# A change to a kernel

A Trainium2 kernel in raw Bass. Each change is traced through the code before it is run; then its result is given, and at the end why.

## The inputs

From the reference program:

~~~python
D_MODEL = 1024
BATCH = 1
SEQ = 128
DEPTH = 4
DEC_BATCH = 1
DEC_SEQ = 128
PAST_LEN = 128
GRID_W = 64
N_MIXERS = 3
N_DN = (DEPTH + 2) // 3
N_SC = (DEPTH + 1) // 3
N_NA = DEPTH // 3
N_DENSE = (DEPTH + 1) // 2
N_MOE = DEPTH // 2
DN_DK = 128
DN_DV = 128
DN_HEADS = D_MODEL // DN_DK
DN_CONV = 3
DN_CHUNK = 64
SC_CONV = 3
NA_HD = 64
NA_HEADS = D_MODEL // NA_HD
WIN_H = 8
WIN_W = 16
NA_QB = WIN_W
NA_KB = 2 * WIN_W
D_FF = 2816
N_EXPERTS = 8
TOP_K = 2
D_FF_EXPERT = 1408
EPS = 1e-6
NEG_INF = -1e30
kernel_name = "hybrid_diffusion_trunk_step"
~~~

The reference program's inputs, by name, type and shape:

~~~text
x_prompt: float32 [1, 128, 1024]
x_sample: float32 [1, 128, 1024]
state_dn: float32 [1, 2, 2, 8, 128, 128]
cache_na_k: float32 [1, 1, 16, 128, 64]
cache_na_v: float32 [1, 1, 16, 128, 64]
c: float32 [1, 1024]
c_ctx: float32 [1024]
ada_w: float32 [4, 1024, 6144]
ada_b: float32 [4, 6144]
norm_mix: float32 [4, 1024]
norm_ffn: float32 [4, 1024]
dn_w_in: float32 [2, 1024, 4096]
dn_w_ab: float32 [2, 1024, 32]
dn_conv: float32 [2, 3, 3072]
dn_a_log: float32 [2, 2, 8]
dn_dt_bias: float32 [2, 2, 8]
dn_norm: float32 [2, 128]
dn_w_out: float32 [2, 1024, 1024]
sc_w_in: float32 [1, 1024, 3072]
sc_conv: float32 [1, 3, 1024]
sc_w_out: float32 [1, 1024, 1024]
na_w_qkv: float32 [1, 1024, 3072]
na_q_norm: float32 [1, 64]
na_k_norm: float32 [1, 64]
na_rpb: float32 [1, 16, 15, 31]
na_w_out: float32 [1, 1024, 1024]
ff_w_gu: float32 [2, 1024, 5632]
ff_w_down: float32 [2, 2816, 1024]
moe_router: float32 [2, 1024, 8]
moe_w_gu: float32 [2, 8, 1024, 2816]
moe_w_down: float32 [2, 8, 1408, 1024]
~~~

## The kernel

This version passes the check below. Parts that the changes do not touch are left out, as marked.

~~~python
from contextlib import ExitStack
import numpy as np
import concourse.bass as bass
from concourse import mybir
ALU = mybir.AluOpType
ACT = mybir.ActivationFunctionType
AX = mybir.AxisListType
F32 = mybir.dt.float32
P = 128
DM = 1024
KC = DM // P
T = 128
NT = 2 * T
DEPTH = 4
H = 8
NH = 16
HD = 64
DFF, DFE, NE, TOP_K = 2816, 1408, 8, 2
N_PAR = 12 + 8 + 3 + 4 + 2
GRID_W, WIN_H, WIN_W = 64, 8, 16
EPS = 1e-6
NEG = -1e30
SLOTS = 11
# ... lines 24 to 32 stand in the diff
    i = np.arange(P)[:, None]
    j = np.arange(P)[None, :]
    c[:, C_ID:C_ID + P] = i == j
    c[:, C_ONE:C_ONE + P] = 1
    c[:, C_TF:C_TF + P] = i <= j
    c[:, C_TB:C_TB + P] = i >= j
    c[:, C_BLK:C_BLK + P] = (i // HD) == (j // HD)
# ... lines 40 to 50 stand in the diff
    def __init__(self):
        self.first, self.slot, self.before, self.arrived = [], [], [], []
        self.scratch, self.scratch_before, self.moe_slot, self.moe_before = {}, {}, {}, {}
        holder, landed, ptr, held, k = [None] * SLOTS, [0] * SLOTS, 0, [], 0
        def add(n, dmas):
            nonlocal ptr
            for _ in range(n):
                while ptr in held:
                    ptr = (ptr + 1) % SLOTS
                landed[ptr] += 16 * dmas
# ... lines 61 to 65 left out
        for l in range(DEPTH):
            f = {}
            if KIND[l] != "sc":
                s0 = ptr if ptr + SCR <= SLOTS else 0
                held = list(range(s0, s0 + SCR))
                self.scratch[l] = s0
# ... lines 72 to 74 left out
            for name, n, d in (("ada", 16, 1), ("in", {"dn": 16, "sc": 12, "na": 12}[KIND[l]], 1), ("out", 4, 1)):
                f[name] = len(self.slot)
                add(n, d)
            if KIND[l] != "sc":
                for s in held:
                    holder[s] = ("scratch", k)
# ... lines 81 to 83 left out
            if l % 2 == 0:
                add(SLOTS * (DFF // DFE), 3)
# ... lines 86 to 91 left out
PLAN = Plan()
DN_LAYERS = [l for l in range(DEPTH) if KIND[l] == "dn"]
def trunk(nc, a, outs):
    y_p, y_s, new_dn, new_k, new_v = outs
    with ExitStack() as ctx:
        def sb(name, shape):
            return ctx.enter_context(nc.sbuf_tensor(name, shape, F32))
        def sem(name):
            return ctx.enter_context(nc.semaphore(name))
        ring = sb("ring", [P, SLOTS, SLOT])
        xT = sb("xT", [P, KC, NT])
        hT = sb("hT", [P, KC, NT])
        cst = sb("cst", [P, NCONST])
# ... lines 105 to 108 left out
        eps = sb("eps", [P, 1])
        rstd = sb("rstd", [P, NT])
        work = sb("work", [P, 10240])
        wab = sb("wab", [P, KC, 32])
        rout = sb("rout", [P, KC, NE])
        arow = sb("arow", [P, 32])
        sm = sb("sm", [P, 24, 32])
        ps = ctx.enter_context(nc.psum_tensor("ps", [P, 8, 512], F32))
        rpad = nc.dram_tensor("rpb_rows", (NH * 3, GRID_W * 127), F32, kind="Internal").ap()
        ident = cst[:, C_ID:C_ID + P]
# ... lines 119 to 129 stand in the diff
            v = work[:, off:off + n]
            if len(dims) == 1:
                return v
            names = "abcd"[:len(dims)]
            return v.rearrange("p (%s) -> p %s" % (" ".join(names), " ".join(names)),
                               **dict(zip(names, dims)))
        def scratch(l, off, *dims):
            s0 = PLAN.scratch[l]
            v = ring[:, s0:s0 + SCR, :].rearrange("p s n -> p (s n)")[:, off:off + int(np.prod(dims))]
            assert off + int(np.prod(dims)) <= SCR * SLOT
            if len(dims) == 1:
                return v
            names = "abcd"[:len(dims)]
            return v.rearrange("p (%s) -> p %s" % (" ".join(names), " ".join(names)),
                               **dict(zip(names, dims)))
        mixT = wk(0, KC, NT)
# ... lines 146 to 148 left out
        gate_s = wk(W1, 3, NT)
        act_s = wk(W1 + 768, 3, NT)
# ... lines 151 to 153 left out
        y_sum = wk(3072, KC, NT)
        y_e = wk(5120, DM)
        G_sel, G_cmb = wk(6144, 2, P), wk(6400, 2, P)
        S_cmb = wk(6656, NT)
        mg_s, ma_s, ma_T = wk(6912, 2, P), wk(7168, 2, P), wk(7424, 2, P)
        iota = wk(7680, P)
        slotv, combv = wk(7808, 2, 2 * NE + 1), wk(7842, 2, 2 * NE + 1)
        rk = wk(7876, 2, 2, NE * NE).rearrange("p a b (e f) -> p a b e f", e=NE)
        rounds = wk(8132, 1).bitcast(mybir.dt.int32)
        sc_b, sc_c = wk(W1, 2, 2, NT), wk(W1 + 1024, 2, 2, NT)
        sc_cu = wk(W2, 2, 2, 2, 130)
        sc_y = wk(W3, 2, 2, NT)
        qT, kT, zT = wk(W1, KC, NT), wk(W2, KC, NT), wk(W3, KC, NT)
        vtok = wk(W4, H, 2, P)
        ktok = hT[:, 0:4, :].rearrange("p a b -> p (a b)").rearrange("p (h n) -> p h n", h=H)
        na_bias = wk(W3, NH, P)
        na_vtok = wk(W4, 2, DM)
        rpb_sb = wk(W4, 127)
        slot_in = [sem(f"slot_in{i}") for i in range(SLOTS)]
        consts_in, x_in, par_in = sem("consts_in"), sem("x_in"), sem("par_in")
        small_in = sem("small_in")
        s0_in, ctx_in, rpb_in, rpb_rows, bias_in = (sem("s0_in"), sem("ctx_in"), sem("rpb_in"),
                                                    sem("rpb_rows"), sem("bias_in"))
        state_out = [sem("state_out0"), sem("state_out1")]
        kv_out, y_out = sem("kv_out"), sem("y_out")
        unit_done = sem("unit_done")
# ... lines 180 to 198 stand in the diff
        moe = {n: sem(f"m_{n}") for n in
             ("p_gu", "p_tr", "p_down", "p_sc", "p_st", "p_ga", "p_ht", "p_rt",
              "a_silu", "a_at", "a_y", "a_s", "a_xg", "a_ht", "a_lg",
              "d_act", "d_y", "d_sc", "d_gc", "d_g", "d_xg", "d_ht", "d_sel", "d_np", "d_lg")}
        ctx.enter_context(nc.allow_non_contiguous_dma("weight panels and small parameters"))
        IN_UNITS = {"dn": 16, "sc": 12, "na": 12}
        PJ0 = {0: 0, 1: 16, 2: 24, 3: 36}
        SL0 = {0: 0, 3: 12}
        L20 = {0: 0, 2: 12, 3: 20}
        VT0, KT0 = {0: 0, 2: 4, 3: 8}, {0: 0, 2: 2, 3: 4}
        MIX0 = {0: 0, 1: 4, 3: 8}
        SMALL = {0: 48, 1: 64, 3: 112}
        FFN0 = {0: 0, 2: 22}
        FB = [0, 1, 7]
# ... lines 213 to 220 stand in the diff
            n = int(np.prod(dims))
            v = sm[:, i, 0:n]
            if len(dims) == 1:
                return v
            names = "abcd"[:len(dims)]
# ... lines 226 to 237 stand in the diff
        def R0(l, p): return scratch(l, 8192 + 256 * p, 2, P)
        def VS(l, p): return scratch(l, 8704 + 256 * p, 2, P)
        def CB(l, b): return scratch(l, 520 * b, 2, 2, 130)
        def CY(l, b): return scratch(l, 1040 + 512 * b, 2, NT)
        def SQ(l, b): return scratch(l, (7168 if KIND[l] == "na" else 2560) + 512 * b, 512)
        def RS(l, b): return scratch(l, (8192 if KIND[l] == "na" else 3584) + 512 * b, 512)
        def SS(p): return scratch(2, 4096 + 768 * p, 2, 384)
        def PT(p): return scratch(2, 5632 + 768 * p, 2, 384)
        kctok, vctx, kctxT = scratch(2, 0, NH * HD), scratch(2, 1024, NH, HD), scratch(2, 2048, KC, P)
        ktok_na = scratch(2, 3072, NH * HD)
# ... lines 248 to 251 left out
        def _(sp):
            sp.dma_start(cst[:], a["consts"]).then_inc(consts_in, 16)
# ... lines 254 to 272 left out
            def panel(n, w, n0, width):
                slot_free(n)
                dst = ring[:, PLAN.slot[n], 0:KC * width].rearrange("p (k n) -> p k n", k=KC)
                sp.dma_start(dst, w[:, n0:n0 + width].rearrange("(k p) n -> p k n", p=P)) \
# ... lines 277 to 336 left out
        def _(po):
            def rows(k, r0, src):
                po.dma_start(prow[r0:r0 + src.shape[0], k, 0:src.shape[1]], src).then_inc(par_in, 16)
# ... lines 340 to 349 left out
            for half in range(2):
                for r, nm in enumerate(("na_q_norm", "na_k_norm")):
                    po.dma_start(prow[r:r + 1, 6, half * HD:(half + 1) * HD], a[nm]).then_inc(par_in, 16)
# ... lines 353 to 360 left out
            def dn_states(l):
# ... lines 362 to 367 left out
                for h in range(H):
                    po.wait_ge(a_o, H * i + h + 1)
# ... lines 370 to 378 left out
            po.dma_start(rpad.rearrange("r (c u) -> r c u", u=127),
                         rpb_sb[0:48, None, :].to_broadcast([48, GRID_W, 127])).then_inc(rpb_rows, 16)
# ... lines 381 to 385 left out
            for r in range(2):
                for r2 in range(2):
                    src = bass.AP(rpad.tensor, (r2 - r + 1) * GRID_W * 127 + 63,
                                  [[126, GRID_W], [3 * GRID_W * 127, NH], [1, GRID_W]])
                    po.dma_start(na_bias[r * GRID_W:(r + 1) * GRID_W, :, r2 * GRID_W:(r2 + 1) * GRID_W],
                                 src).then_inc(bias_in, 16)
# ... lines 392 to 404 left out
            for out in state_out:
                po.wait_ge(out, 8 * H * len(DN_LAYERS))
        @block.tensor
        def _(pe):
            def mm(out, lhsT, rhs, start=True, stop=True, **kw):
                return pe.matmul(out, lhsT, rhs, start=start, stop=stop, **kw)
# ... lines 411 to 474 left out
            def sums(l, w, src_bank, mat):
# ... lines 476 to 478 left out
                mm(ps[:, src_bank, :], mat, SQ(l, w % 2)).then_inc(p_l2, 1)
            def deltanet(l):
# ... lines 481 to 487 left out
                for g in range(2):
                    for k in range(KC):
                        mm(ps[:, 6, 32 * g:32 * g + 32], hT[:, k, g * P:(g + 1) * P], wab[:, k, :],
                           k == 0, k == KC - 1)
                mm(ps[:, 6, 64:96], ones[0:1, :], arow[0:1, :]).then_inc(p_ab, 1)
                pe.wait_ge(a_sl, SL0[l] + 12)
                for m in range(4):
                    if m >= 2:
                        pe.wait_ge(d_vt, VT0[l] + m - 1)
                    for c in range(4):
                        h, g = 2 * m + c // 2, c % 2
                        ins = pe.transpose(ps[:, 4 + m % 2, c * P:(c + 1) * P],
                                           mixT[:, h, g * P:(g + 1) * P], ident)
# ... lines 501 to 505 left out
                for m in range(2):
                    for c in range(4):
                        ins = pe.transpose(ps[:, 4 + m, c * P:(c + 1) * P], kT[:, 4 * m + c, 0:P], ident)
                    ins.then_inc(p_kt, 1)
                pe.wait_ge(d_gate, 3 * i + 2)
                for d in range(2):
                    mm(ps[:, 7, 16 * d:16 * d + 16], tri[d], sv(G_, 32)[:, 16 * d:16 * d + 16])
                mm(ps[:, 7, 32:64], ones, sv(G_, 32)).then_inc(p_ab, 1)
                pe.wait_ge(s0_in, 32 * (i + 1))
                pe.wait_ge(d_kt, KT0[l] + 2)
                def combos():
                    for d in range(2):
                        for g in range(2):
                            yield 2 * d + g, d, g
                def cols(b, c):
                    return ps[:, b, c * P:(c + 1) * P]
                def s_kk(h, p, hd, X, Y, Z):
                    if hd % H < 2:
                        pe.wait_ge(d_gate, 3 * i + 3)
                    if h >= 2:
                        pe.wait_ge(a_o, hd - 1)
                    for c, d, g in combos():
                        k = (2 * d + g) * H + h
                        mm(cols(X, c), sv(G_, 32)[:, k:k + 1].to_broadcast([P, P]), tri[d])
                    for g in range(2):
                        q, kk = qT[:, h, g * P:(g + 1) * P], kT[:, h, g * P:(g + 1) * P]
                        mm(cols(Y, g), kk, kk)
                        mm(cols(Y, 2 + g), kk, q)
# ... lines 534 to 581 stand in the diff
                    for g in range(2):
                        terms = [(MM(l, p)[:, 2 * d + g, :], QD(l, p)[:, 2 * d + g, :]) for d in range(2)]
                        if g == 1:
                            terms += [(S0(l)[:, d, h, :], QE(l, p)[:, d, :]) for d in range(2)]
                        for t, (x, y) in enumerate(terms):
                            mm(cols(Y, g), x, y, t == 0, t == len(terms) - 1)
# ... lines 588 to 596 stand in the diff
                        for p in range(2):
                            step(h0 + p, p, H * i + h0 + p, 2 + 2 * p, 3 + 2 * p, 6 + p)
                for m in range(4):
                    sums(l, 8 + m, 2 + m % 2, ones)
                pe.wait_ge(d_mix, MIX0[l] + 4)
            def shortconv(l):
                u = PLAN.first[l]["in"]
                for n in range(12):
                    j, part = n // 3, n % 3
                    if n >= 2:
# ... lines 607 to 613 left out
            def attention(l):
# ... lines 615 to 620 left out
                for m in range(2):
                    for c in range(4):
                        ins = pe.transpose(ps[:, 6 + m, c * P:(c + 1) * P],
                                           kctok[:, (4 * m + c) * P:(4 * m + c + 1) * P], ident)
                    ins.then_inc(p_ct, 1)
                pe.wait_ge(a_pj, PJ0[l] + 12)
                for m in range(4):
                    if m >= 2:
                        pe.wait_ge(d_vt, VT0[l] + m - 1)
                    for c in range(4):
                        ch, g = 4 * (m % 2) + c, m // 2
                        ins = pe.transpose(ps[:, 4 + m % 2, c * P:(c + 1) * P],
                                           mixT[:, ch, g * P:(g + 1) * P], ident)
# ... lines 634 to 638 left out
                for m in range(2):
                    for c in range(4):
                        ins = pe.transpose(ps[:, 4 + m, c * P:(c + 1) * P], kT[:, 4 * m + c, 0:P], ident)
# ... lines 642 to 684 left out
            def experts(l):
# ... lines 686 to 706 left out
                mm(ps[:, 3, P:2 * P], ones, tri[0]).then_inc(moe["p_rt"], 1)
# ... lines 708 to 733 left out
                def turn(q, j, first):
# ... lines 735 to 737 left out
                    pe.transpose(ps[:, 6 + j % 2, 0:P], ma_s[:, j % 2, :], ident).then_inc(moe["p_tr"], 1)
                def down(q, j, first):
                    pe.wait_ge(moe["a_at"], q * SLOTS + (j + 1))
                    if j == 0 and not first:
                        pe.wait_ge(moe["a_y"], q)
                        pe.wait_ge(moe["d_y"], q)
# ... lines 744 to 748 left out
                def scatter(q, m):
                    if m == 0:
                        pe.wait_ge(moe["a_y"], q + 1)
                        pe.wait_ge(moe["d_y"], q + 1)
# ... lines 753 to 790 left out
                last = pe.snap(q0 + n_more)
# ... lines 792 to 848 left out
        def _(act):
            chained = [0]
            def link(ins):
                chained[0] += 1
                ins.then_inc(a_chain, 1)
                act.wait_ge(a_chain, chained[0])
            def f(out, in_, fn, **kw):
                return act.activation(out, in_, fn, **kw)
            act.wait_ge(d_pro, 6)
            f(csil[:].rearrange("p g k -> p (g k)"), par[:, 8, 0:16], ACT.Silu).then_inc(a_pro, 1)
            def norm(s):
                for half in range(2):
                    if s > 0:
                        act.wait_ge(d_x, 4 * s - 2 + 2 * half)
                    else:
                        act.wait_ge(d_pro, 6)
                    f(hT[:, 4 * half:4 * half + 4, :], xT[:, 4 * half:4 * half + 4, :], ACT.Square).then_inc(a_sq, 1)
                act.wait_ge(p_ss, s + 1)
                link(f(rstd[:], ps[:, 7, 0:NT], ACT.Ln, scale=1.0 / DM, bias=eps[:, 0:1]))
                f(rstd[:], rstd[:], ACT.Exp, scale=-0.5).then_inc(a_rs, 1)
                l, m = s // 2, s % 2
                for k in range(KC):
                    act.wait_ge(d_h, 8 * s + k + 1)
                    f(hT[:, k, P:NT], mixT[:, k, P:NT], ACT.Identity, scale=gsc[:, m, k, 1:2],
                      bias=mod[:, 24 * m + k, 1:2]).then_inc(a_h, 1)
            def group(l, w, src, scale):
                f(SQ(l, w % 2), src, ACT.Square).then_inc(a_l2sq, 1)
            def groups(l, srcs, w0, scale, ready):
                n = len(srcs)
                for w in range(0, n + 2, 2):
                    if w < n:
                        for v in (w, w + 1):
# ... lines 881 to 883 left out
                            group(l, w0 + v, srcs[v], scale)
                    if w >= 2:
                        both = (w0 + w - 2, w0 + w - 1)
                        for v in both:
# ... lines 888 to 890 left out
                            f(RS(l, v % 2), ps[:, 2 + v % 2, :], ACT.Ln, scale=scale, bias=eps[:, 0:1]) \
                                .then_inc(a_l2n, 1)
                        for v in both:
                            act.wait_ge(a_l2n, L20[l] + v + 1)
                            f(RS(l, v % 2), RS(l, v % 2), ACT.Exp, scale=-0.5).then_inc(a_l2r, 1)
            def deltanet(l):
                i = DN_LAYERS.index(l)
                u = PLAN.first[l]["in"]
                dest = [pair(t, w) for t in (qT, kT, mixT) for w in range(4)]
                act.wait_ge(d_conv, 13 * i + 1)
                for w in range(17):
                    if w < 16:
                        act.wait_ge(unit_done, u + w + 1)
                        if w < 12:
                            if w >= 2:
                                act.wait_ge(d_conv, 13 * i + w)
                            f(CB(l, w % 2).rearrange("p c g n -> p (c g) n")[:, :, 1:129], ps4(w % 2),
                              ACT.Copy).then_inc(a_pj, 1)
# ... lines 909 to 914 left out
                groups(l, [pair(qT, w) for w in range(4)] + [pair(kT, w) for w in range(4)], 0, 1.0,
                       lambda w: act.wait_ge(a_sl, SL0[l] + 12) if w == 0 else None)
                act.wait_ge(d_gate, 3 * i + 1)
                f(sv(EXPA, 16), sv(DTB, 32)[:, 0:16], ACT.Exp)
                f(sv(EB, 32), sv(BCP, 32), ACT.Exp, scale=-1.0)
                link(f(sv(AU, 32), sv(U_, 32), ACT.Abs))
                link(f(sv(EX, 32), sv(AU, 32), ACT.Exp, scale=-1.0))
                f(sv(LN1, 32), sv(EX, 32), ACT.Ln, bias=ones[:, 0:1]).then_inc(a_gate, 1)
                act.wait_ge(d_gate, 3 * i + 3)
                f(sv(EG, 32), sv(GC, 32), ACT.Exp)
                f(sv(KD, 32), sv(TG, 32), ACT.Exp).then_inc(a_gate, 1)
                def flat(t):
# ... lines 927 to 948 stand in the diff
                            step(h0 + p, p, H * i + h0 + p, 2 + 2 * p, 3 + 2 * p)
                groups(l, [pair(mixT, m) for m in range(4)], 8, 1.0 / P,
                       lambda w: act.wait_ge(a_o, H * (i + 1)) if w == 0 else None)
            def shortconv(l):
                u = PLAN.first[l]["in"]
                for j in range(4):
                    if j >= 2:
                        act.wait_ge(d_mix, MIX0[l] + j - 1)
                    for part, t in ((0, sc_b), (1, sc_c)):
                        act.wait_ge(unit_done, u + 3 * j + part + 1)
                        f(t[:, j % 2].rearrange("p c n -> p (c n)"), ps[:, (3 * j + part) % 2, :],
                          ACT.Copy).then_inc(a_pj, 1)
            def attention(l):
                u = PLAN.first[l]["in"]
                dest = [pair(t, w) for t in (qT, kT, mixT) for w in range(4)]
                for w in range(12):
                    act.wait_ge(unit_done, u + w + 1)
                    f(dest[w], ps[:, w % 2, :], ACT.Copy).then_inc(a_pj, 1)
                groups(l, [pair(qT, w) for w in range(4)] + [pair(kT, w) for w in range(4)], 0, 1.0 / HD,
                       lambda w: act.wait_ge(a_pj, PJ0[l] + 12) if w == 0 else None)
                def soft(j):
# ... lines 970 to 973 left out
                    for hh in range(2):
                        ins = f(SS(p)[:, hh, P:3 * P], ps[:, 2 * p + hh, P:3 * P], ACT.Copy)
                    ins.then_inc(a_cp, 1)
                def expo(j):
                    p = j % 2
                    act.wait_ge(d_max, j + 1)
                    for hh in range(2):
                        for m, (x, y) in enumerate(((0, 2 * P), (2 * P, 3 * P))):
                            ins = f(SS(p)[:, hh, x:y], SS(p)[:, hh, x:y], ACT.Exp,
                                    bias=sv(MX4, 32)[:, 8 * p + 2 * m + hh:8 * p + 2 * m + hh + 1],
                                    accum_out=sv(MX4, 32)[:, 8 * p + 4 + 2 * m + hh:8 * p + 5 + 2 * m + hh])
                    ins.then_inc(a_exp, 1)
                def after(j):
                    p = j % 2
                    act.wait_ge(p_pt, j + 1)
                    f(PT(p)[:, 0, :], ps[:, 4, 0:384], ACT.Copy).then_inc(a_pt, 1)
                    act.wait_ge(p_av, j + 1)
                    f(mixT[:, j, :], ps[:, 6 + p, 0:NT], ACT.Copy).then_inc(a_mix, 1)
# ... lines 992 to 998 left out
            def experts(l):
                i, q0 = l // 2, done[0]
                act.wait_ge(moe["d_lg"], i + 1)
                f(sv(CMB, 16), sv(CMB, 16), ACT.Exp).then_inc(moe["a_lg"], 1)
                for m in range(0, 4, 2):
                    act.wait_ge(moe["p_ht"], 4 * i + m + 1)
                    f(h_tok[:, m // 2, 0:512], ps[:, 4 + m, :], ACT.Copy).then_inc(moe["a_ht"], 1)
                def tokens(q, first):
# ... lines 1007 to 1009 left out
                    f(xg[:, 0:4, :].rearrange("p k n -> p (k n)"), ps[:, 4, :], ACT.Copy).then_inc(moe["a_xg"], 1)
                def turned(q, j, first):
# ... lines 1012 to 1014 left out
                    f(ma_T[:, j % 2, :], ps[:, 6 + j % 2, 0:P], ACT.Copy).then_inc(moe["a_at"], 1)
                def output(q):
                    act.wait_ge(moe["p_down"], q * SLOTS + SLOTS)
                    f(y_e[:, 0:512], ps[:, 2, :], ACT.Copy).then_inc(moe["a_y"], 1)
                def body(q, first):
                    for j in range(SLOTS):
# ... lines 1021 to 1030 left out
                        if j == 7:
                            act.wait_ge(moe["p_st"], q + 1)
                            f(S_cmb, ps[:, 4, 0:NT], ACT.Copy).then_inc(moe["a_s"], 1)
# ... lines 1034 to 1040 left out
                last = act.snap(q0 + n_more)
# ... lines 1042 to 1044 left out
            def ffn(l):
                c0 = FFN0[l]
                def unit(it, j, first):
# ... lines 1048 to 1050 left out
                    f(gate_s[:, j % 3, :], ps[:, FB[j % 3], 0:NT], ACT.Silu).then_inc(a_silu, 1)
# ... lines 1052 to 1062 left out
        def _(dve):
            chained = [0]
            def link(ins):
                chained[0] += 1
                ins.then_inc(d_chain, 1)
                dve.wait_ge(d_chain, chained[0])
            tt, ts, stt, cp = dve.tensor_tensor, dve.tensor_scalar, dve.scalar_tensor_tensor, dve.tensor_copy
            dve.memset(eps[:], EPS)
            for b in range(4):
                dve.wait_ge(p_pro, b + 1)
                cp(pair(xT, b), ps[:, 2 + b, :]).then_inc(d_pro, 1)
# ... lines 1074 to 1079 left out
            ts(sv(GQ, 2)[:, 0:1], ones[:, 0:1], float(HD) ** -0.5, None, ALU.mult).then_inc(d_pro, 2)
            def modulation(l):
                dve.wait_ge(d_x, 8 * l)
                for i in range(17):
                    if i < 16:
# ... lines 1085 to 1087 left out
                        cp(ada_rows[:, i % 2, :], ps[:, i % 2, 0:384]).then_inc(d_ae, 1)
# ... lines 1089 to 1104 left out
            def norm(s):
                m = s % 2
                dve.wait_ge(a_rs, s + 1)
                for k in range(KC):
                    link(tt(mixT[:, k, :], xT[:, k, :], rstd[:], ALU.mult))
                    ts(hT[:, k, 0:P], mixT[:, k, 0:P], gsc[:, m, k, 0:1], mod[:, 24 * m + k, 0:1],
                       ALU.mult, ALU.add).then_inc(d_h, 1)
# ... lines 1112 to 1122 left out
            def conv(ys, xs, ws):
                def v(t):
                    return t.rearrange("p (g n) -> p g n", g=2)
                for tap, first in ((1, True), (0, False), (2, False)):
                    for c in range(2):
# ... lines 1128 to 1130 left out
                        else:
                            ins = stt(v(ys[c]), x, ws[c](tap), v(ys[c]), ALU.mult, ALU.add)
# ... lines 1133 to 1135 left out
            def deltanet(l):
# ... lines 1137 to 1153 left out
                link(cp(sv(DTB, 32), ps[:, 6, 64:96]))
                dtb = sv(DTB, 32)[:, 16:32].rearrange("p (d h) -> p d h", d=2)
                link(tt(sv(U_, 2, 2, H), ab[:, :, :, 0, :], dtb[:, :, None, :].to_broadcast([P, 2, 2, H]), ALU.add))
                cp(sv(BCP, 2, 2, H), ab[:, :, :, 1, :])
                ts(sv(MAX0, 32), sv(U_, 32), 0.0, None, ALU.max).then_inc(d_gate, 1)
                dve.wait_ge(rpb_rows, 16)
                for m in range(4):
                    dve.wait_ge(p_vt, VT0[l] + m + 1)
                    cp(vtok[:, 2 * m:2 * m + 2].rearrange("p h g n -> p (h g n)"), ps[:, 4 + m % 2, :]).then_inc(d_vt, 1)
                for w in range(8):
                    t = pair(qT if w < 4 else kT, w % 4)
                    dve.wait_ge(a_l2r, L20[l] + w + 1)
                    stt(t, t, float(P) ** -0.5 if w < 4 else 1.0, RS(l, w % 2), ALU.mult, ALU.mult).then_inc(d_l2, 1)
                dve.wait_ge(a_gate, 2 * i + 1)
                link(tt(sv(B1, 32), sv(MAX0, 32), sv(LN1, 32), ALU.add))
                expa = sv(EXPA, 16).rearrange("p (d h) -> p d h", d=2)
                for g in range(2):
                    stt(sv(G_, 2, 2, H)[:, :, g, :], sv(B1, 2, 2, H)[:, :, g, :], -1.0, expa, ALU.mult, ALU.mult)
                link(ts(sv(EB, 32), sv(EB, 32), 1.0, None, ALU.add))
                dve.reciprocal(sv(BETA, 32), sv(EB, 32)).then_inc(d_gate, 1)
                for m in range(2):
                    dve.wait_ge(p_kt, KT0[l] + m + 1)
# ... lines 1176 to 1181 stand in the diff
                link(tt(sv(BKD, 32), sv(BETA, 32), sv(KD, 32), ALU.mult))
# ... lines 1183 to 1252 stand in the diff
                            step(h0 + p, p, H * i + h0 + p, 2 + 2 * p, 3 + 2 * p, 6 + p)
                for m in range(4):
                    dve.wait_ge(a_l2r, L20[l] + 8 + m + 1)
                    t = pair(mixT, m)
                    ins = stt(t, t, par[:, 4 + l, 72:73], RS(l, m % 2), ALU.mult, ALU.mult)
                    ins.then_inc(d_l2, 1)
                    dve.wait_ge(d_l2, L20[l] + 8 + m + 1)
                    tt(t, t, pair(zT, m), ALU.mult).then_inc(d_mix, 1)
            def shortconv(l):
                u = PLAN.first[l]["in"]
# ... lines 1263 to 1266 left out
                for j in range(4):
# ... lines 1268 to 1270 left out
                    tt(sc_cu[:, b].rearrange("p c g n -> p (c g) n")[:, :, 1:129],
                       sc_c[:, b].rearrange("p c (g n) -> p (c g) n", g=2), ps4((3 * j + 2) % 2),
                       ALU.mult).then_inc(d_prod, 1)
# ... lines 1274 to 1277 left out
                    tt(mixT[:, 2 * j:2 * j + 2, :], sc_y[:, b], sc_b[:, b], ALU.mult).then_inc(d_mix, 1)
            def attention(l):
                dve.wait_ge(bias_in, 64)
                link(tt(na_bias, na_bias, cst[:, None, C_NAM:C_NAM + P].to_broadcast([P, NH, P]), ALU.add))
                for m in range(2):
                    dve.wait_ge(p_ct, m + 1)
                    cp(kctxT[:, 4 * m:4 * m + 4, :].rearrange("p c n -> p (c n)"), ps[:, 6 + m, :]).then_inc(d_ct, 1)
                for m in range(4):
                    dve.wait_ge(p_vt, VT0[l] + m + 1)
                    cp(na_vtok[:, m // 2, 512 * (m % 2):512 * (m % 2) + 512], ps[:, 4 + m % 2, :]).then_inc(d_vt, 1)
                link(ts(sv(GQ, 2)[:, 1:2], par[:, 6, 0:1], sv(GQ, 2)[:, 0:1], None, ALU.mult))
                for w in range(8):
                    t = pair(qT if w < 4 else kT, w % 4)
                    dve.wait_ge(a_l2r, L20[l] + w + 1)
                    stt(t, t, sv(GQ, 2)[:, 1:2] if w < 4 else par[:, 6, 1:2], RS(l, w % 2),
                        ALU.mult, ALU.mult).then_inc(d_l2, 1)
                for m in range(2):
                    dve.wait_ge(p_kt, KT0[l] + m + 1)
                    cp(ktok_na[:, 512 * m:512 * m + 512], ps[:, 4 + m, :]).then_inc(d_kt, 1)
                def local(j):
# ... lines 1298 to 1307 left out
                    ts(mx, mx, -1.0, None, ALU.mult).then_inc(d_max, 1)
# ... lines 1309 to 1319 left out
                for j in range(KC):
# ... lines 1321 to 1324 left out
                    cp(PT(j % 2)[:, 1, :], ps[:, 5, 0:384]).then_inc(d_pt, 1)
            done = [0]
            def routing(l):
# ... lines 1328 to 1344 left out
                ts(sel, sel, float(TOP_K), None, ALU.is_lt).then_inc(moe["d_sel"], 1)
                dve.wait_ge(moe["d_sel"], i + 1)
                tt(e, lg, mx[:, 0:2, None].to_broadcast([P, 2, NE]), ALU.subtract).then_inc(moe["d_lg"], 1)
# ... lines 1348 to 1364 left out
                ts(rounds, mx[:, 1:2], float(NE - 1), None, ALU.add).then_inc(moe["d_np"], 1)
                dve.wait_ge(moe["d_np"], i + 1)
                for m in range(1, 4, 2):
                    dve.wait_ge(moe["p_ht"], 4 * i + m + 1)
                    cp(h_tok[:, m // 2, 512:1024], ps[:, 4 + m, :]).then_inc(moe["d_ht"], 1)
            def experts(l):
                i, q0 = l // 2, done[0]
                routing(l)
                def col(t, g, q):
                    return t[:, g, q:q + 1] if isinstance(q, int) else t[:, g, bass.ds(q, 1)]
# ... lines 1375 to 1387 left out
                def tokens(q, first):
# ... lines 1389 to 1391 left out
                    cp(xg[:, 4:8, :].rearrange("p k n -> p (k n)"), ps[:, 5, :]).then_inc(moe["d_xg"], 1)
                def output(q):
                    dve.wait_ge(moe["p_down"], q * SLOTS + SLOTS)
                    cp(y_e[:, 512:1024], ps[:, 3, :]).then_inc(moe["d_y"], 1)
                def add_up(q, m):
                    dve.wait_ge(moe["p_sc"], q * 4 + (m + 1))
                    t = pair(y_sum, m)
                    tt(t, t, ps[:, 4 + m % 2, :], ALU.add).then_inc(moe["d_sc"], 1)
# ... lines 1400 to 1423 left out
                last = dve.snap(q0 + n_more)
# ... lines 1425 to 1459 left out
            for m in range(4):
                dve.wait_ge(p_fin, m + 1)
                cp(xtok[:, m // 2, 512 * (m % 2):512 * (m % 2) + 512], ps[:, [0, 1, 6, 7][m], :]).then_inc(d_fin, 1)
# ... lines 1463 to 1480 left out
~~~

## The check

Each version is built for the chip and then run in the instruction-level simulator with its race detector on. The run must end, and the outputs must be finite and agree with the reference within bounds. A version can fail by a data race, a semaphore race, a deadlock, NaN or inf, wrong values, a read of memory that it has not written, or a refusal by the build. The simulator fills memory that was never written with NaN and refuses most reads of bytes that still belong to an earlier tile.

## Change 1, to the kernel above

~~~diff
--- before.py
+++ after.py
@@ -24,9 +24,10 @@
 SLOT = 3072
 SCR = 3
 LEV = 6
+HB = 64
 KIND = ["dn", "sc", "na", "dn"]
-C_ID, C_ONE, C_TF, C_TB, C_BLK, C_NAM, C_LEV = 0, 128, 256, 384, 512, 640, 768
-C_RK = C_LEV + LEV * 2 * P
+C_ID, C_ONE, C_TF, C_TB, C_BLK, C_NAM, C_IDC, C_LEV = 0, 128, 256, 384, 512, 640, 768, 832
+C_RK = C_LEV + LEV * 2 * HB
 NCONST = C_RK + NE * NE
 def shape_constants():
     c = np.zeros((P, NCONST), np.float32)
@@ -40,11 +41,15 @@
     qc, kc = i % GRID_W, j % GRID_W
     start = np.clip(qc - WIN_W // 2, 0, GRID_W - WIN_W)
     c[:, C_NAM:C_NAM + P] = np.where((kc >= start) & (kc < start + WIN_W), 0.0, NEG)
+    i, j = np.arange(P)[:, None] % HB, np.arange(HB)[None, :]
+    c[:, C_IDC:C_IDC + HB] = i == j
+    def below(i, j, b):
+        return ((i // (2 * b)) == (j // (2 * b))) & ((i // b) % 2 == 1) & ((j // b) % 2 == 0)
     for l in range(LEV):
-        b = 1 << l
-        m = ((i // (2 * b)) == (j // (2 * b))) & ((i // b) % 2 == 1) & ((j // b) % 2 == 0)
-        c[:, C_LEV + 2 * l * P:C_LEV + (2 * l + 1) * P] = m
-        c[:, C_LEV + (2 * l + 1) * P:C_LEV + (2 * l + 2) * P] = m.T
+        m = [-1.0 * below(i, j, 1 << l), -1.0 * below(j, i, 1 << l)]
+        for d in range(2):
+            x = C_LEV + (2 * l + d) * HB
+            c[:, x:x + HB] = m[1 - d if l == 0 else d]
     c[:, C_RK:] = (np.arange(NE)[:, None] > np.arange(NE)[None, :]).reshape(-1)
     return c
 class Plan:
@@ -119,11 +124,10 @@
         ones = cst[:, C_ONE:C_ONE + P]
         tri = [cst[:, C_TF:C_TF + P], cst[:, C_TB:C_TB + P]]
         blk64 = cst[:, C_BLK:C_BLK + P]
-        def level(l, transposed=False):
-            v = cst[:, C_LEV + 2 * l * P:C_LEV + (2 * l + 2) * P].rearrange("p (d n) -> p d n", d=2)
-            if transposed:
-                return [v[:, 1, :], v[:, 0, :]]
-            return [v[:, 0, :], v[:, 1, :]]
+        identc = cst[:, C_IDC:C_IDC + HB]
+        def level(l):
+            v = cst[:, C_LEV + 2 * l * HB:C_LEV + (2 * l + 2) * HB].rearrange("p (d n) -> p d n", d=2)
+            return v[:, :, None, :].to_broadcast([P, 2, 2, HB])
         def wk(off, *dims):
             n = int(np.prod(dims))
             assert off + n <= 10240
@@ -180,19 +184,18 @@
         p_pro, p_ss, p_gu, p_ab, p_at = (sem("p_" + n) for n in ("pro", "ss", "gu", "ab", "at"))
         d_ae, d_ar = sem("d_ae"), sem("d_ar")
         p_l2, p_vt, p_kt, p_ct, p_fin = (sem("p_" + n) for n in ("l2", "vt", "kt", "ct", "fin"))
-        p_kk, p_m, p_mu, p_t, p_y, p_z, p_tz, p_o = (
-            sem("p_" + n) for n in ("kk", "m", "mu", "t", "y", "z", "tz", "o"))
+        p_kk, p_w, p_ut, p_y, p_z, p_tz, p_o = (
+            sem("p_" + n) for n in ("kk", "w", "ut", "y", "z", "tz", "o"))
         p_s, p_pt, p_av = sem("p_s"), sem("p_pt"), sem("p_av")
         d_chain, d_pro, d_mod, d_x, d_h, d_prod, d_act, d_mix, d_conv, d_l2, d_vt, d_kt, d_ct = (
             sem("d_" + n) for n in ("chain", "pro", "mod", "x", "h", "prod", "act", "mix", "conv", "l2",
                                     "vt", "kt", "ct"))
         d_gate, d_fin = sem("d_gate"), sem("d_fin")
-        d_dec, d_qd, d_m, d_u, d_r0, d_y, d_z, d_v = (
-            sem("d_" + n) for n in ("dec", "qd", "m", "u", "r0", "y", "z", "v"))
+        d_qd, d_m, d_r0, d_v = (sem("d_" + n) for n in ("qd", "m", "r0", "v"))
         d_loc, d_max, d_p, d_pt = (sem("d_" + n) for n in ("loc", "max", "p", "pt"))
         a_chain, a_pro, a_sq, a_rs, a_h, a_pj, a_sl, a_silu, a_l2sq, a_l2n, a_l2r, a_gate = (
             sem("a_" + n) for n in ("chain", "pro", "sq", "rs", "h", "pj", "sl", "silu", "l2sq", "l2n", "l2r", "gate"))
-        a_dec, a_qe, a_t, a_o = (sem("a_" + n) for n in ("dec", "qe", "t", "o"))
+        a_qe, a_ut, a_y, a_z, a_o = (sem("a_" + n) for n in ("qe", "ut", "y", "z", "o"))
         a_cp, a_exp, a_pt, a_mix = (sem("a_" + n) for n in ("cp", "exp", "pt", "mix"))
         o_z = sem("o_z")
         moe_in = [sem(f"moe_in{x}") for x in range(SLOTS)]
@@ -213,8 +216,8 @@
         ROWS = [64, 64, 64, 64, 73, 24, 2, 73, 16]
         def last_in(j):
             return 3 if j >= 3 else {0: 2, 1: 2, 2: 5}[j]
-        def nth(hd, k):
-            return 2 * (LEV - 1) * (hd // 2) + 2 * k + hd % 2 + 1
+        def nth(hd, k, per):
+            return 2 * per * (hd // 2) + 2 * k + hd % 2 + 1
         def ps4(b):
             return ps[:, b, :].rearrange("p (c n) -> p c n", c=4)
         def sv(i, *dims):
@@ -226,12 +229,14 @@
             return v.rearrange("p (%s) -> p %s" % (" ".join(names), " ".join(names)),
                                **dict(zip(names, dims)))
         DTB, EXPA, U_, BCP, MAX0, AU, EX, LN1, EB, G_, B1, BETA, GC, TG, EG, KD, NEG_EG, BKD = range(18)
+        NEG_GC = MAX0
         LG, CMB, MX4, GQ, SEL, MX = range(18, 24)
         def AT(l, p): return scratch(l, 2560 * p, 4, P)
         def QD(l, p): return scratch(l, 2560 * p + 512, 4, P)
         def TT(l, p): return scratch(l, 2560 * p + 1024, 4, P)
-        def UU(l, p): return scratch(l, 2560 * p + 1536, 4, P)
+        def UT(l, p): return scratch(l, 2560 * p + 1536, 2, 4, HB)
         def MM(l, p): return scratch(l, 2560 * p + 2048, 4, P)
+        def MW(l, p): return scratch(l, 2560 * p + 2048, 4, HB)
         def S0(l): return scratch(l, 5120, 2, H, P)
         def STG(l, p): return scratch(l, 7168 + 256 * p, 2, P)
         def QE(l, p): return scratch(l, 7680 + 256 * p, 2, P)
@@ -534,48 +539,62 @@
                     for d in range(2):
                         ins = mm(cols(Z, d), kT[:, h, P:NT], S0(l)[:, d, h, :])
                     ins.then_inc(p_kk, 1)
-                def s_t(lev):
+                def blocks():
+                    for c in range(4):
+                        for b in range(2):
+                            yield c, slice(HB * b, HB * b + HB)
+                def utps(Y, half, c, r):
+                    x = HB * (4 * half + c)
+                    return ps[r, Y, x:x + HB]
+                def s_t(h, p, hd, X, Y, Z):
+                    pe.wait_ge(d_qd, hd + 1)
+                    pe.wait_ge(a_qe, hd + 1)
+                    t = UT(l, p)[:, 1]
+                    for c, r in blocks():
+                        mm(utps(Y, 0, c, r), t[r, c, :], identc[r, :], c == 0, False, skip_group_check=True)
+                    for c, r in blocks():
+                        ins = mm(utps(Y, 1, c, r), identc[r, :], t[r, c, :], False, False, skip_group_check=True)
+                    ins.then_inc(p_ut, 1)
+                def s_w(lev):
                     def f(h, p, hd, X, Y, Z):
-                        if lev == 0:
-                            pe.wait_ge(d_qd, hd + 1)
-                            pe.wait_ge(a_qe, hd + 1)
-                        else:
-                            pe.wait_ge(d_u, nth(hd, lev - 1))
-                        for c, d, g in combos():
-                            ins = pe.transpose(cols(X, c), UU(l, p)[:, c, :], ident)
-                        ins.then_inc(p_t, 1)
+                        pe.wait_ge(a_ut, nth(hd, lev - 1, LEV))
+                        for c, r in blocks():
+                            ins = mm(ps[r, X, HB * c:HB * c + HB], AT(l, p)[r, c, r], UT(l, p)[r, 0, c, :])
+                        ins.then_inc(p_w, 1)
                     return f
-                def s_m(lev):
+                def s_ut(lev):
                     def f(h, p, hd, X, Y, Z):
-                        pe.wait_ge(a_t, nth(hd, lev - 1))
-                        for c, d, g in combos():
-                            ins = mm(cols(X, c), AT(l, p)[:, c, :], TT(l, p)[:, c, :])
-                        ins.then_inc(p_m, 1)
-                    return f
-                def s_mu(lev):
-                    def f(h, p, hd, X, Y, Z):
-                        pe.wait_ge(d_m, nth(hd, lev - 1))
-                        for c, d, g in combos():
-                            ins = mm(cols(Y, c), MM(l, p)[:, c, :], UU(l, p)[:, c, :])
-                        ins.then_inc(p_mu, 1)
+                        pe.wait_ge(d_m, nth(hd, lev - 1, LEV - 1))
+                        last = lev == LEV - 1
+                        if not last:
+                            for c, r in blocks():
+                                mm(utps(Y, 0, c, r), UT(l, p)[r, 1, c, :], MW(l, p)[r, c, :], False, False,
+                                   skip_group_check=True)
+                        for c, r in blocks():
+                            ins = mm(utps(Y, 1, c, r), MW(l, p)[r, c, :], UT(l, p)[r, 1, c, :], False, last,
+                                     skip_group_check=True)
+                        ins.then_inc(p_ut, 1)
                     return f
                 def s_y(h, p, hd, X, Y, Z):
-                    pe.wait_ge(d_u, nth(hd, LEV - 2))
+                    pe.wait_ge(a_ut, nth(hd, LEV - 1, LEV))
                     pe.wait_ge(d_r0, hd + 1)
-                    for c, d, g in combos():
-                        ins = mm(cols(X, c), UU(l, p)[:, c, :], vtok[:, h, 0, :] if g == 0 else R0(l, p)[:, d, :])
+                    for c, r in blocks():
+                        v = vtok[:, h, 0, :] if c % 2 == 0 else R0(l, p)[:, c // 2, :]
+                        ins = mm(ps[r, X, c * P:(c + 1) * P], UT(l, p)[r, 1, c, :], v[r, :], c == 0, False,
+                                 skip_group_check=True)
                     ins.then_inc(p_y, 1)
+                lo, hi = slice(0, HB), slice(HB, P)
+                half = [(0, lo, hi), (2, hi, lo), (1, lo, hi), (3, hi, lo)]
                 def s_z(h, p, hd, X, Y, Z):
-                    pe.wait_ge(d_y, hd + 1)
-                    for c, d, g in combos():
-                        src, dst = (slice(0, 64), slice(64, 128)) if d == 0 else (slice(64, 128), slice(0, 64))
+                    pe.wait_ge(a_y, hd + 1)
+                    for c, src, dst in half:
                         ins = mm(ps[dst, Y, c * P:(c + 1) * P], AT(l, p)[src, c, dst], MM(l, p)[src, c, :])
                     ins.then_inc(p_z, 1)
                 def s_tz(h, p, hd, X, Y, Z):
-                    pe.wait_ge(d_z, hd + 1)
-                    for c, d, g in combos():
-                        dst = slice(64, 128) if d == 0 else slice(0, 64)
-                        ins = mm(ps[dst, X, c * P:(c + 1) * P], UU(l, p)[dst, c, dst], TT(l, p)[dst, c, :])
+                    pe.wait_ge(a_z, hd + 1)
+                    for c, src, dst in half:
+                        ins = mm(ps[dst, X, c * P:(c + 1) * P], UT(l, p)[dst, 1, c, :], TT(l, p)[dst, c, :], False,
+                                 True, skip_group_check=True)
                     ins.then_inc(p_tz, 1)
                 def s_o(h, p, hd, X, Y, Z):
                     pe.wait_ge(d_v, hd + 1)
@@ -588,9 +607,9 @@
                     for d in range(2):
                         ins = mm(cols(Y, 2 + d), ktok[:, h, :], VS(l, p)[:, d, :])
                     ins.then_inc(p_o, 1)
-                steps = [s_kk, s_t(0)]
+                steps = [s_kk, s_t]
                 for lev in range(1, LEV):
-                    steps += [s_m(lev), s_mu(lev)] + ([s_t(lev)] if lev < LEV - 1 else [])
+                    steps += [s_w(lev), s_ut(lev)]
                 steps += [s_y, s_z, s_tz, s_o]
                 for h0 in range(0, H, 2):
                     for step in steps:
@@ -927,22 +946,35 @@
                     return t.rearrange("p c n -> p (c n)")
                 def s_qe(h, p, hd, X, Y):
                     act.wait_ge(p_kk, hd + 1)
-                    f(QE(l, p), ps4(X)[:, 1:4:2, :], ACT.Exp).then_inc(a_qe, 1)
-                def s_dec(h, p, hd, X, Y):
-                    act.wait_ge(d_dec, hd + 1)
-                    f(flat(TT(l, p)), flat(TT(l, p)), ACT.Exp).then_inc(a_dec, 1)
-                def s_t(lev):
+                    f(QE(l, p), ps4(X)[:, 1:4:2, :], ACT.Exp)
+                    for d in range(2):
+                        for g in range(2):
+                            k = (2 * d + g) * H + h
+                            ins = f(TT(l, p)[:, 2 * d + g, :], ps4(X)[:, 2 * d + g, :], ACT.Exp,
+                                    bias=sv(NEG_GC, 32)[:, k:k + 1])
+                    ins.then_inc(a_qe, 1)
+                def s_ut(lev):
                     def g(h, p, hd, X, Y):
-                        act.wait_ge(p_t, nth(hd, lev))
-                        f(flat(TT(l, p)), ps[:, X, :], ACT.Copy).then_inc(a_t, 1)
+                        act.wait_ge(p_ut, nth(hd, lev, LEV))
+                        first = 256 if lev == LEV - 1 else 0
+                        last = 256 if lev == 0 else 512
+                        f(UT(l, p).rearrange("p u c n -> p (u c n)")[:, first:last], ps[:, Y, first:last],
+                          ACT.Copy).then_inc(a_ut, 1)
                     return g
+                def s_y(h, p, hd, X, Y):
+                    act.wait_ge(p_y, hd + 1)
+                    f(flat(MM(l, p)), ps[:, X, :], ACT.Copy).then_inc(a_y, 1)
+                def s_z(h, p, hd, X, Y):
+                    act.wait_ge(p_z, hd + 1)
+                    f(TT(l, p)[HB:P, 0:2, :], ps4(Y)[HB:P, 0:2, :], ACT.Copy, scale=-1.0)
+                    f(TT(l, p)[0:HB, 2:4, :], ps4(Y)[0:HB, 2:4, :], ACT.Copy, scale=-1.0).then_inc(a_z, 1)
                 def s_o(h, p, hd, X, Y):
                     act.wait_ge(p_o, hd + 1)
                     if hd >= 2:
                         act.wait_ge(state_out[p], 16 * (hd // 2))
                     f(mixT[:, h, :], ps[:, Y, 0:NT], ACT.Copy)
                     f(flat(STG(l, p)), ps[:, Y, NT:2 * NT], ACT.Copy).then_inc(a_o, 1)
-                steps = [s_qe, s_dec] + [s_t(x) for x in range(LEV - 1)] + [s_o]
+                steps = [s_qe] + [s_ut(x) for x in range(LEV)] + [s_y, s_z, s_o]
                 for h0 in range(0, H, 2):
                     for step in steps:
                         for p in range(2):
@@ -1176,6 +1208,7 @@
                     cp(ktok[:, 4 * m:4 * m + 4].rearrange("p h n -> p (h n)"), ps[:, 4 + m, :]).then_inc(d_kt, 1)
                 dve.wait_ge(p_ab, 2 * i + 2)
                 link(cp(sv(GC, 32), ps[:, 7, 0:32]))
+                ts(sv(NEG_GC, 32), sv(GC, 32), -1.0, None, ALU.mult)
                 tt(sv(TG, 32), ps[:, 7, 32:64], sv(GC, 32), ALU.subtract).then_inc(d_gate, 1)
                 dve.wait_ge(a_gate, 2 * i + 2)
                 ts(sv(NEG_EG, 32), sv(EG, 32), -1.0, None, ALU.mult)
@@ -1183,70 +1216,46 @@
                 def col(k, d, g, h):
                     n = (2 * d + g) * H + h
                     return sv(k, 32)[:, n:n + 1]
-                def halves(t, m, out, op):
-                    for d in range(2):
-                        ins = tt(out[:, 2 * d:2 * d + 2, :], t[:, 2 * d:2 * d + 2, :],
-                                 m[d][:, None, :].to_broadcast([P, 2, P]), op)
-                    return ins
-                def s_dec(h, p, hd, X, Y, Z):
+                def every(k, n, h):
+                    return sv(k, 4, H)[:, 0:4:4 // n, h:h + 1].to_broadcast([P, n, P])
+                trib = cst[:, C_TF:C_TF + 2 * P].rearrange("p (d n) -> p d n", d=2)[:, :, None, :] \
+                    .to_broadcast([P, 2, 2, P])
+                def four(t):
+                    return t.rearrange("p (d g) n -> p d g n", d=2)
+                def s_r0(h, p, hd, X, Y, Z):
                     dve.wait_ge(p_kk, hd + 1)
-                    dve.wait_ge(a_qe, hd + 1)
-                    for d in range(2):
-                        for g in range(2):
-                            c = 2 * d + g
-                            ins = ts(TT(l, p)[:, c, :], ps[:, X, c * P:(c + 1) * P], col(GC, d, g, h), 0.0,
-                                     ALU.subtract, ALU.min)
-                    ins.then_inc(d_dec, 1)
                     for d in range(2):
                         ins = stt(R0(l, p)[:, d, :], ps[:, Z, d * P:(d + 1) * P], col(NEG_EG, d, 1, h),
                                   vtok[:, h, 1, :], ALU.mult, ALU.add)
                     ins.then_inc(d_r0, 1)
-                    tt(QE(l, p), QE(l, p), qT[:, h, None, P:NT].to_broadcast([P, 2, P]), ALU.mult)
+                    dve.wait_ge(a_qe, hd + 1)
+                    link(tt(four(TT(l, p)), four(TT(l, p)), trib, ALU.min))
                 def s_qd(h, p, hd, X, Y, Z):
-                    dve.wait_ge(a_dec, hd + 1)
-                    link(halves(TT(l, p), tri, TT(l, p), ALU.mult))
                     for d in range(2):
-                        tt(QD(l, p)[:, 2 * d:2 * d + 2, :], ps4(Y)[:, 2:4, :], TT(l, p)[:, 2 * d:2 * d + 2, :], ALU.mult)
                         for g in range(2):
                             c = 2 * d + g
                             ins = stt(AT(l, p)[:, c, :], ps4(Y)[:, g, :], col(BETA, d, g, h), TT(l, p)[:, c, :],
                                       ALU.mult, ALU.mult)
                     link(ins)
-                    link(halves(AT(l, p), level(0, True), MM(l, p), ALU.mult))
-                    tt(UU(l, p), ident[:, None, :].to_broadcast([P, 4, P]), MM(l, p), ALU.subtract).then_inc(d_qd, 1)
+                    for b in range(2):
+                        r = slice(HB * b, HB * b + HB)
+                        ins = tt(four(MW(l, p))[r], four(AT(l, p))[r, :, :, r], level(0)[r], ALU.mult)
+                    link(ins)
+                    tt(UT(l, p)[:, 1], MW(l, p), identc[:, None, :].to_broadcast([P, 4, HB]), ALU.add)
+                    tt(four(QD(l, p)), ps4(Y)[:, None, 2:4, :].to_broadcast([P, 2, 2, P]), four(TT(l, p)),
+                       ALU.mult).then_inc(d_qd, 1)
+                    tt(QE(l, p), QE(l, p), qT[:, h, None, P:NT].to_broadcast([P, 2, P]), ALU.mult)
                 def s_m(lev):
                     def f(h, p, hd, X, Y, Z):
-                        dve.wait_ge(p_m, nth(hd, lev - 1))
-                        halves(ps4(X), level(lev), MM(l, p), ALU.mult).then_inc(d_m, 1)
+                        dve.wait_ge(p_w, nth(hd, lev - 1, LEV - 1))
+                        tt(four(MW(l, p)), ps[:, X, 0:4 * HB].rearrange("p (d g n) -> p d g n", d=2, g=2), level(lev),
+                           ALU.mult).then_inc(d_m, 1)
                     return f
-                def s_u(lev):
-                    def f(h, p, hd, X, Y, Z):
-                        dve.wait_ge(p_mu, nth(hd, lev - 1))
-                        tt(UU(l, p), UU(l, p), ps4(Y), ALU.subtract).then_inc(d_u, 1)
-                    return f
-                def s_y(h, p, hd, X, Y, Z):
-                    dve.wait_ge(p_y, hd + 1)
-                    cp(MM(l, p), ps4(X)).then_inc(d_y, 1)
-                def s_z(h, p, hd, X, Y, Z):
-                    dve.wait_ge(p_z, hd + 1)
-                    cp(TT(l, p)[64:128, 0:2, :], ps4(Y)[64:128, 0:2, :])
-                    cp(TT(l, p)[0:64, 2:4, :], ps4(Y)[0:64, 2:4, :]).then_inc(d_z, 1)
                 def s_v(h, p, hd, X, Y, Z):
                     dve.wait_ge(p_tz, hd + 1)
-                    m = MM(l, p)
-                    tt(m[64:128, 0:2, :], m[64:128, 0:2, :], ps4(X)[64:128, 0:2, :], ALU.subtract)
-                    link(tt(m[0:64, 2:4, :], m[0:64, 2:4, :], ps4(X)[0:64, 2:4, :], ALU.subtract))
-                    for d in range(2):
-                        ts(VS(l, p)[:, d, :], m[:, 2 * d, :], col(BKD, d, 0, h), None, ALU.mult)
-                    for d in range(2):
-                        for g in range(2):
-                            c = 2 * d + g
-                            ins = ts(m[:, c, :], m[:, c, :], col(BETA, d, g, h), None, ALU.mult)
-                    ins.then_inc(d_v, 1)
-                steps = [s_dec, s_qd]
-                for lev in range(1, LEV):
-                    steps += [s_m(lev), s_u(lev)]
-                steps += [s_y, s_z, s_v]
+                    tt(VS(l, p), ps4(X)[:, 0:4:2, :], every(BKD, 2, h), ALU.mult)
+                    tt(MM(l, p), ps4(X), every(BETA, 4, h), ALU.mult).then_inc(d_v, 1)
+                steps = [s_r0, s_qd] + [s_m(lev) for lev in range(1, LEV)] + [s_v]
                 for h0 in range(0, H, 2):
                     for step in steps:
                         for p in range(2):
~~~

### Trace

**Step 1. The hunks in order.**
- Constants: `HB = 64`, `C_IDC = 768`, `C_LEV = 832`. The masks shrink to 64 columns, gain a sign, and are swapped at level 0.
- Views: `identc`, and `level` broadcast to [P,2,2,64].
- Semaphores: p_m, p_mu, p_t, d_dec, d_u, d_y, d_z, a_dec and a_t go. p_w, p_ut, a_ut, a_y and a_z come.
- `nth` gains `per`. `NEG_GC` reuses slot MAX0. `UT` takes UU's 512 columns, and `MW` is the first 256 columns of MM.
- PE: s_t, s_w, s_ut, s_y, s_z and s_tz use 64-row blocks in banks X and Y.
- ACT: decay Exp into TT, then copies of UT, Y and -Z.
- DVE: NEG_GC, s_r0, s_qd, s_m and s_v.

**Step 2. Constant layout.** C_RK = 832 + 6·2·64 = 1600 and NCONST = 1664. `i % HB` is [128,1] and `j` is [1,64], so `below(i,j,b)` and `below(j,i,b)` both broadcast to [128,64]. At l = 5, 2b = 64 and the mask spans one block. `level(5)` reads columns 1472 to 1599, which stops before C_RK.

**Step 3. Is the algebra the same inverse?** AT holds source rows and target columns, so for d = 0 it is upper triangular. At level 0, d = 0 takes `m[1]`, the negative upper mask, so MW = -AT₀ and UT[:,1] = I - AT₀ = Uᵀ. s_t forms `t.T @ identc` = U in half 0 and `identc.T @ t` = Uᵀ in half 1. s_w gives AU. Since U is block diagonal, masking AU gives A_level·U, negated by the constants. s_ut adds (Uᵀ)ᵀ·MW = -U·A_level·U to half 0, and its transpose to half 1. At level 5 half 0 is skipped and ACT copies only columns 256 to 511, the Uᵀ that s_y and s_tz read. For d = 1 the masks mirror. The algebra agrees.

**Step 4. Do the start flags keep the accumulation?** In s_t, c = 0 starts for r = 0:64, then for 64:128. The Trainium skill's page "PSUM — Partial Sum Buffer" says a start clears the bank's bits only on the 32-partition quadrants written. The second start therefore leaves the first block's bits set. The other blocks find clear bits and overwrite. No start touches Y again until s_z: s_w writes X, and the other head uses banks 4 and 5. Levels 1 to 5 therefore add. In X, s_y likewise starts at c = 0 per half and s_tz adds with start False, while s_z between them starts only in Y. Final X = Y0 - U·Z on the dependent half, which matches the old subtraction.

**Step 5. Counts.** `nth` for head 0, level 0 is 1; for head 1 it is 2. With per = 6, head 2 level 0 is 13, after twelve increments of p_ut (s_t plus five s_ut, two heads). a_ut also has six per head. p_w and d_m have five and use `LEV - 1`: head 2, lev 1 gives 11, and the last, head 7 lev 5, gives 30 + 8 + 2 = 40. Across DN layers hd runs on to 15, which keeps parity. a_y, a_z, p_y, p_z, p_tz and d_v rise once per head in hd order. Every engine loops step by step with p inside, so the orders match.

**Step 6. Can a wait cycle arise?** One head runs p_kk → a_qe → d_qd → p_ut → a_ut → p_w → d_m → p_ut and so on, then p_y → a_y → p_z → a_z → p_tz → d_v → p_o → a_o. DVE's s_r0 needs only p_kk and a_qe, and ACT's s_qe needs only p_kk. With both heads interleaved, each wait names an earlier step of another engine. No cycle is found.

**Step 7. Bank hand-overs.** Is ACT still reading Y when s_ut(lev) adds? PE passed a_ut(lev-1) in s_w(lev). Is DVE reading X when s_w(lev+1) writes? PE passed d_m(lev) in s_ut(lev). s_y's write of X follows d_m(5). ACT reads X in s_y, and PE returns to X only after a_z. s_t overwrites Y only after `d_qd`, now on the QD product, the last DVE read of Y. Decay in X is read by ACT, covered by the a_qe wait in s_t. DVE no longer reads X there, and reads Z alone. The next s_kk waits a_o ≥ hd-1, covering the same p's last Y read.

**Step 8. Do row tiles collide?** In s_w, rows 0:64 write partitions 0:64 and rows 64:128 write 64:128, often in one bank. The PSUM page measures the error for two row tiles in one bank × quadrant; these are different quadrants. s_z crosses, lo to hi and hi to lo, and its neighbours again write different quadrants. Both tile accesses start at 0 or 64.

**Step 9. SBUF hazards.** Is NEG_GC ready for ACT's bias? It is written after `link(cp(GC))` and before the TG op that raises d_gate. ACT waited `3 * i + 3` before EG. MAX0's last reader, the B1 op, is linked earlier. TT's `min` is linked before s_qd. The last AT write and the last MW write are linked before their readers, and DVE is strict FIFO. The QE product now follows the d_qd increment, yet PE reads QE only in s_o after d_v, a later DVE increment. MW lies inside MM: s_ut(5) finishes reading before p_y, after which ACT writes MM. DVE rewrites MM after p_tz, behind s_z's read. ACT's TT rewrite in s_z follows the QD and AT reads through d_qd.

**Step 10. Shapes and operands.** `four(AT)[r, :, :, r]` is [64,2,2,64], with MW and mask on the same start partition. Tensor_tensor with three free dims already occurs in `sv(U_, 2, 2, H)`. Each DVE op has at most one PSUM input. `every(BKD, 2, h)` picks combos 0 and 2, the g = 0 columns. s_v drops the subtraction and scales X by BETA, as the old pair did. ACT Copy with `scale=-1.0` follows the func(scale·in) form. s_v reads 128 × 512 of X, all written by s_y.

**Step 11. Does the unclamped Exp break anything?** The old code took `min` with 0 before Exp. Now TT = exp(GC[j] - GC[i]), then min with the 0/1 triangle. On the kept side the exponent is at most 0 and the value at most about 1, so min changes nothing material. On the discarded side the exponent is positive over up to 127 tokens, and past about 88 gives +inf. `min(inf, 0)` is 0, not NaN, unlike a product with 0. So inf would be erased before any matmul. Whether it occurs depends on gate inputs not printed, and whether an intermediate inf is refused is not shown.

**Step 12. Weighing.** No ordering, counting or algebra fault is found. The remaining risks are the transient overflow of step 11, then the simulator's view of the matmuls under `skip_group_check`. The riskiest new access is the accumulation into Y across levels with ACT reads between; it is closed by `pe.wait_ge(a_ut, nth(hd, lev - 1, LEV))` with the per-half start in s_t. The forecast is a pass, with E the likeliest failure.

Verdict before the run: it passes the check (chance of passing: 77 in 100).

### Result

The version produced NaN or inf.

~~~text
NonfiniteError: dt.float32@ps_set+2304:[[4096, 128], [1, 128]]_acted has 659 nonfinite elements, 4.022216796875%
~~~

## Trying a fix

Step 11 found this. `ps_set+2304` is bank 4, columns 256 to 383: X for `p` = 1, combo 2 (`d` = 1, `g` = 0), whose unclamped `ACT.Exp` gives 659 nonfinite elements. The repair must cap the exponent at 0 before Exp.

~~~diff
--- before.py
+++ after.py
@@ -230,5 +230,4 @@
                                **dict(zip(names, dims)))
         DTB, EXPA, U_, BCP, MAX0, AU, EX, LN1, EB, G_, B1, BETA, GC, TG, EG, KD, NEG_EG, BKD = range(18)
-        NEG_GC = MAX0
         LG, CMB, MX4, GQ, SEL, MX = range(18, 24)
         def AT(l, p): return scratch(l, 2560 * p, 4, P)
@@ -951,7 +950,8 @@
                         for g in range(2):
                             k = (2 * d + g) * H + h
-                            ins = f(TT(l, p)[:, 2 * d + g, :], ps4(X)[:, 2 * d + g, :], ACT.Exp,
-                                    bias=sv(NEG_GC, 32)[:, k:k + 1])
-                    ins.then_inc(a_qe, 1)
+                            ins = f(TT(l, p)[:, 2 * d + g, :], ps4(X)[:, 2 * d + g, :], ACT.Relu, scale=-1.0,
+                                    bias=sv(GC, 32)[:, k:k + 1])
+                    link(ins)
+                    f(flat(TT(l, p)), flat(TT(l, p)), ACT.Exp, scale=-1.0).then_inc(a_qe, 1)
                 def s_ut(lev):
                     def g(h, p, hd, X, Y):
@@ -1209,5 +1209,4 @@
                 dve.wait_ge(p_ab, 2 * i + 2)
                 link(cp(sv(GC, 32), ps[:, 7, 0:32]))
-                ts(sv(NEG_GC, 32), sv(GC, 32), -1.0, None, ALU.mult)
                 tt(sv(TG, 32), ps[:, 7, 32:64], sv(GC, 32), ALU.subtract).then_inc(d_gate, 1)
                 dve.wait_ge(a_gate, 2 * i + 2)
~~~

Relu of `GC[i] - x` is never negative, so Exp with scale -1.0 yields exp(min(x - GC[i], 0)), at most 1, and the triangle `min` still clears the discarded side. `link` orders the two passes, and `a_qe` still rises once per head after the last read of X. GC is ready through `d_gate`. The new risk is small. What the first fault may hide is greater: PSUM groups left open during reads, or another error in the block solve. Chance of passing: 82 in 100.

The patched version passed the check.

The run confirms that capping the argument clears the nonfinite result and that no second fault stops this check, though the version was not run on a chip. The patch cures the overflow and keeps the decay on ACT. It gives up the single biased pass and `NEG_GC`: four Relu passes, a `link` wait and one Exp replace four Exps. `trib` still masks. Removing `NEG_GC` was not tested alone.

## Why change 1 failed

The deciding rule is that each activation result must be finite, even one that is erased later; it comes from the message. Before the change, `0.0, ALU.subtract, ALU.min` bounded the argument before Exp, and the change left only a `min` with `trib` after it. By the code, `min` with 0 would erase the infinities before any matmul, so only the checker objects (not run on a chip).

The trace in hindsight. Step 11 went wrong in its weighing. It found the right line and effect, then set the fault aside because "whether an intermediate inf is refused is not shown". Yet the check lists "NaN or inf" as a failure of its own, beside its rule on outputs, and does not limit it to outputs.

The magnitude was also left unestimated. GC is a cumulative sum through `tri[d]` of G_, which is minus softplus (`MAX0` + `LN1`) times an exponential. A mean decay of only about 0.7 per token reaches 88 over 127 tokens, and softplus at zero is already 0.69. The inputs behind it are not printed, so the code alone shows that overflow was within easy reach, and only the run shows that it occurred.

Step 12 kept this overflow as a remaining risk but forecast a pass at 77 in 100, and it called the accumulation into Y the riskiest new access, which was not where the run failed. The patched version passed with that accumulation and its `skip_group_check` groups untouched. The recounted waits of steps 5, 7 and 9 hold.

To carry over. When a change moves a clamp from before an Exp to after it, bound the Exp's argument on the masked side too; a later min that restores finite values does not satisfy a check on each activation result.
